# A change to a kernel

A Trainium2 kernel in raw Bass. Each change is traced through the code before it is run; then its result is given, and at the end why.

## The inputs

From the reference program:

~~~python
D_MODEL = 1024
BATCH = 1
SEQ = 512
DEPTH = 2
CHUNK = 64
Q_BLOCK = 128
RMS_EPS = 1e-6
ROPE_THETA = 500000.0
MLA_ROPE_THETA = 10000.0
MACARON_WEIGHT = 0.5
N_MOD = 9
D_FF = 2816
FOX_HEADS = 8
FOX_HD = 64
FOX_GATE_BIAS = 3.0
DSA_HEADS = 8
DSA_HD = 64
DSA_ROT = DSA_HD // 4
IDX_HEADS = 4
IDX_HD = 64
IDX_ROT = IDX_HD // 4
DSA_TOPK_MAX = 256
MLA_HEADS = 8
MLA_NOPE = 128
MLA_ROPE = 64
MLA_V = 128
MLA_Q_LORA = 384
MLA_KV_LORA = 256
MLA_DOWN = MLA_Q_LORA + MLA_KV_LORA + MLA_ROPE
HYB_SIZES = (FOX_HEADS * FOX_HD, FOX_HEADS * FOX_HD, FOX_HEADS * FOX_HD, FOX_HEADS,
             DSA_HEADS * DSA_HD, DSA_HEADS * DSA_HD, DSA_HEADS * DSA_HD,
             IDX_HEADS * IDX_HD, IDX_HEADS, IDX_HD)
HYB_IN = sum(HYB_SIZES)
HYB_OUT = FOX_HEADS * FOX_HD + DSA_HEADS * DSA_HD
N_EVEN = (DEPTH + 1) // 2
N_ODD = DEPTH // 2
D_FF_2 = 4 * D_MODEL
EPS = 1e-6
NEG_BIG = -1e30
M_HEADS = 4
M_DIM = D_MODEL // 16
M_WIDTH = M_HEADS * M_DIM
M_CONV = 4
M_CHUNK = 128
def setup_inputs(seed=0):
    out = dict(first_inputs(seed))
    for name, value in second_inputs(seed + 1).items():
        if name != "x":
            out[name + "_2"] = value
    return out
def setup_inputs(seed=0):
    import zlib
    import numpy as np
    out = dict(_drawn_inputs(seed))
    spreads = {}
    factors = {'norm_g': 5.083,
     'fox_b_f': 3.504,
     'mla_q_norm': 8.0,
     'mla_kv_norm': 8.0,
     'mlstm_norm_g_2': 8.0,
     'diff_q_norm_g_2': 7.515,
     'diff_k_norm_g_2': 7.57,
     'diff_subln_g_2': 4.37,
     'hgrn_lb_param_2': 3.283,
     'hgrn_norm_g_2': 8.0}
    for name, (base, spread) in spreads.items():
        noise = np.random.default_rng([zlib.crc32(name.encode()), seed]).standard_normal(out[name].shape)
        drawn = base * np.exp(spread * noise) if base else spread * noise
        out[name] = __import__('jax').numpy.asarray(drawn.astype(out[name].dtype))
    for name, factor in factors.items():
        out[name] = (out[name] * factor).astype(out[name].dtype)
    return out
~~~

## The kernel

This version passes the check below. Parts that the changes do not touch are left out, as marked.

~~~python
import math
from contextlib import ExitStack
import numpy as np
import concourse.bass as bass
from concourse import mybir
F32 = mybir.dt.float32
F32R = mybir.dt.float32r
I32 = mybir.dt.int32
U32 = mybir.dt.uint32
ALU = mybir.AluOpType
ACT = mybir.ActivationFunctionType
AX = mybir.AxisListType
P = 128
T = 512
NB = T // P
D = 1024
DC = D // P
# ... lines 18 to 39 left out
CONSTS = [("ones", P), ("eps", 1), ("invf16", 1), ("invf64", 1), ("ident", P), ("blk64", P), ("rot16", P),
# ... lines 41 to 89 left out
class Place:
    def __init__(self, eng, sems):
# ... lines 92 to 95 left out
        self.norm = self.sq = self.silu = self.tu = self.ur = 0
        self.rope = self.unit = self.prob = self.head = self.duo = self.slot = 0
        self.cols, self.owed = UP0, False
        self.wo = False
        self.seen = {}
    def got(self, name, n=1):
        self.seen[name] = self.seen.get(name, 0) + n
        self.eng.wait_ge(self.sems(name), self.seen[name])
# ... lines 104 to 114 left out
class Fresh:
    def __init__(self, high, first, late=0, gates=None):
        self.high, self.first, self.late, self.gates = high, first, late, gates
# ... lines 118 to 126 left out
def build(nc, x, small, consts, consts2, pos, adab, w, out):
    with ExitStack() as ctx:
        sems = {}
        def s(name):
            if name not in sems:
                sems[name] = ctx.enter_context(nc.semaphore(name))
            return sems[name]
# ... lines 134 to 144 left out
        wk = sb("wk", [P, 6, T])
        tabs = sb("tabs", [P, 4, T])
        ring = sb("ring", [P, RING, SLAB])
        S = sb("S", [P, 2, T])
# ... lines 149 to 171 left out
        u_hi2 = over("u_hi2", [P, DC, T], "wk")
        kv_high = over("kv_high", [P, 2, T], "wk", 4)
# ... lines 174 to 177 left out
        sqa = wk[:, 3, :]
# ... lines 179 to 186 left out
        XBS = ctx.enter_context(nc.psum_tensor("XB", [P, 4, T], F32))
        XB = [XBS[:, i, :] for i in range(4)]
# ... lines 189 to 222 left out
        OD = [tabs[:, 0:3, :].rearrange("p a b -> p (a b)").rearrange("p (j t) -> p j t", j=2),
              wk[:, 0:3, :].rearrange("p a b -> p (a b)").rearrange("p (j t) -> p j t", j=2)]
        def cc(name, a=0, n=None):
            t, (o, wd) = (cst, COFF[name]) if name in COFF else (cst2, COFF2[name])
            return t[:, o + a:o + (wd if n is None else a + n)]
# ... lines 228 to 230 left out
        def square_home(c, late, second=False):
            if second:
                return tabs[:, 2 + c % 2, :] if c else rt[:, :]
            return sq[:, c % 2, :] if c else rstd[:, :] if late else sqa
        def square_bank(c):
            return XB[2 + c % 2][:, :] if 0 < c < DC - 2 else square_home(c, False)
        def root4(b=0, n=1):
            return st[:, 58 + b:58 + b + n]
        def cum_tile(hh):
            return u[:, hh, :] if hh >= 4 else (rt[:, :], rstd[:, :], tabs[:, 0, :], tabs[:, 1, :])[hh]
# ... lines 241 to 245 left out
        masks = wk[:, 4, 0:2 * P]
# ... lines 247 to 255 left out
        def ones_row(rows, n=T):
            return cc("ones", 0, 1)[rows, :].to_broadcast([rows.stop - rows.start, n])
        def sp_(name, a=0, n=1):
            return sm[:, SOFF[name][0] + a:SOFF[name][0] + a + n]
        def blk(b):
            return slice(b * P, (b + 1) * P)
# ... lines 262 to 278 left out
        for l in range(DEPTH):
            ORDER += [(f"in{l}", 10, DC * 256, 0, 1), (f"inv{l}", 4, DC * 256, 0, 1), (f"wo{l}", 4, DC * 256, 0, 1)]
# ... lines 281 to 391 left out
                pl.ada += n_ada
            for c in range(DC):
                g = GROUPS - DC + c
                sp.wait_ge(s(f"lin_taken{g % 2}"), g // 2 + 1)
                sp.dma_start(out[:, c:c + 1, :], h[:, c:c + 1, :]).then_inc(s("out_stored"), 16)
            sp.wait_ge(s("out_stored"), 16 * DC)
        @block.tensor
        def _(pe):
            pl = Place(pe, s)
            def mm(o, lhsT, rhs, start=True, stop=True):
                return pe.matmul(o, lhsT=lhsT, rhs=rhs, start=start, stop=stop)
            def ada_columns(a, n):
                pe.wait_ge(s("ada_summed"), a + n)
                cols = ada_cols[:, 0:8 * n].rearrange("p (i j) -> p i j", j=4)
                for j in range(4):
                    last = mm(XB[3][32 * j:32 * j + 32, 0:2 * n], quads[:, :], cols[:, :, j])
                last.then_inc(s("ada_col"), 1)
            def linear(name, kind, src, after=None, fresh=None, amid=None):
                n, width, _ = WIDTH[name]
                n_ada = beside(pl, name)
                cut = name in CUT
                def products(o, c, n_c, a, b):
                    passes = ((a[0], b[0]), (a[0], b[1]), (a[1], b[0])) if cut else ((a, b),)
                    for i, (x_, y_) in enumerate(passes):
                        last = mm(o, x_, y_, start=c == 0 and i == 0, stop=c == n_c - 1 and i == len(passes) - 1)
                    return last
                def body(k, it):
                    slab, group = pl.slab + k, pl.group + k
                    slot, p = slab % RING, group % 2
                    if group >= 2:
                        pe.wait_ge(s(f"lin_taken{p}"), at(group // 2, it, RING // 2))
                    if cut:
                        if BESIDE[pl.cut + k]:
                            pe.wait_ge(s("wo_cut"), wo_cuts(pl.cut + k))
                        else:
                            pe.wait_ge(s("w_cut"), at(normal_cuts(pl.cut + k), it, RING))
                        high, rest = w_high(pl.cut + k, width), w_lo[:, slot, 0:width]
                    else:
                        pe.wait_ge(s(f"w_in{slot}"), at(16 * (slab // RING + 1), it, 16))
                    r = ring[:, slot, 0:width]
                    def weights(cols):
                        return (high[:, cols], rest[:, cols]) if cut else r[:, cols]
                    def tokens_of(c, b):
                        return tuple(x_[:, blk(b)] for x_ in src(c)) if cut else src(c)[:, blk(b)]
                    if kind == "down":
                        for c in range(width // P):
                            last = products(LP[p][:, 0, :], c, width // P, weights(blk(c)), src(c))
                    elif kind == "fm" and k == 0 and fresh is not None:
                        n_c = width // 256
                        def cols(c, f):
                            return slice(c * 256 + f * P, c * 256 + f * P + P)
                        for c in range(n_c):
                            pe.wait_ge(s("u_high"), fresh.first + c + 1)
                            for f in range(2):
                                mm(LP[p][:, f, :], high[:, cols(c, f)], fresh.high[:, c, :], start=c == 0, stop=False)
# ... lines 447 to 455 stand in the diff
                            for f in range(2):
                                last = mm(LP[p][:, f, :], high[:, cols(c, f)], u_lo[:, c, :], start=False,
                                          stop=c == n_c - 1)
                    elif kind == "fm":
                        for c in range(width // 256):
                            for f in range(2):
                                last = products(LP[p][:, f, :], c, width // 256,
                                                weights(slice(c * 256 + f * P, c * 256 + f * P + P)), src(c))
                            if amid and c == width // 512 - 1:
                                amid(k)
                    else:
                        for b in range(NB):
                            for c in range(width // 256):
                                last = products(LPF[p][:, b * 256:(b + 1) * 256], c, width // 256,
                                                tokens_of(c, b), weights(slice(c * 256, (c + 1) * 256)))
                    last.then_inc(s("lin_done"), 1)
                    if k == 0 and fresh is not None and fresh.late:
                        spread(fresh.late)
                    if after:
                        after(k)
                slab_loop(pe, n, body, peel=peeled(pl, name, n, n_ada))
                pl.slab += n
                pl.group += n
                pl.ada += n_ada
                if n_ada and kind == "fm":
                    ada_columns(*ada_batch(pl))
                pl.cut += n if cut else 0
            def fill(n, bank=XB[3]):
                for _ in range(n):
                    mm(bank[:, 0:256], cc("ident"), cc("causal", 0, 256))
            def fill_heads(n, times):
# ... lines 487 to 514 stand in the diff
                    for b in range(NB):
                        mm(XB[3][:, blk(b)], first4[:, b:b + 1].to_broadcast([P, P]), cc("ident"))
                for b in range(NB):
                    last = mm(XB[0][:, blk(b)], root4(b).to_broadcast([P, P]), cc("ident"))
                last.then_inc(s("rstd_spread"), 1)
                fill(filled)
            def mixed(name):
                ready = set()
                def src(c):
                    if c not in ready:
                        ready.add(c)
                        pl.got("mix_cut")
                    return mixed_high(name, c), u_lo[:, c, :]
                return src
            def input_of(high):
                def src(c):
                    return high[:, c, :], u_lo[:, c, :]
# ... lines 532 to 538 stand in the diff
                return input_of(high), fresh
            def late_norm(twice=False, gates=None):
                fresh = Fresh(u_hi2, pl.ur, 2 if twice else 1, gates)
                pl.ur += DC
                return input_of(u_hi2), fresh
            def hidden_src(n, per=1):
                first, high, low = pl.low, big_r[:, 0:n, :], big_r[:, n:2 * n, :]
                pl.low += n // per
                used = set()
                def src(c):
                    if c // per not in used:
                        used.add(c // per)
                        pe.wait_ge(s("h_cut"), first + c // per + 1)
                    return high[:, c, :], low[:, c, :]
                return src
            def ffn(up, down):
                src, fresh = norm(u_hi1, up == "gu00")
                linear(up + "a", "fm", src, fresh=fresh)
                linear(down + "a", "down", hidden_src(FC // 2))
                linear(up + "b", "fm", src)
                linear(down + "b", "down", hidden_src(FC // 2))
            def rotate(chunks, weights):
                for i, c in enumerate(chunks):
                    if pl.rope + i >= 2:
                        pe.wait_ge(s("rope_done"), pl.rope + i - 1)
                    mm(XB[1 + (pl.rope + i) % 2][:, :], weights, big[:, c, :]).then_inc(s("rot_done"), 1)
                pl.rope += len(chunks)
            def diff_attention(l, score, val, beside):
                n_units = DIFF_H * NB
                u0, p0, h0 = 2 * l * n_units, pl.prob, pl.head
                for n in range(n_units + 3):
                    if n < n_units:
                        hh, qb = divmod(n, NB)
                        for m in range(2):
                            k = 2 * n + m
                            if k >= 3:
                                pe.wait_ge(s("diff_max"), u0 + k - 2)
                            score(hh, m, qb, XB[k % 3]).then_inc(s("diff_scores"), 1)
                    fill_heads(n, {0: 5, 2: 5, 6: 2, 8: 2, 9: 3, 11: 2, 13: 3, 16: 5, 18: 2}.get(n, 0))
                    beside(n)
                    if 0 <= n - 2 < n_units:
                        i, qb = n - 2, (n - 2) % NB
                        if i:
                            pe.wait_ge(s("pt_done"), p0 + i)
                        pe.wait_ge(s("probs_done"), p0 + i + 1)
                        for b in range(qb + 1):
                            last = pe.transpose(XB[3][:, blk(b)], wk[:, 4 + i % 2, blk(b)], cc("ident"))
                        last.then_inc(s("transposed"), 1)
                    if n >= 3:
                        i = n - 3
                        hh, qb = divmod(i, NB)
                        if qb == 0 and h0 + hh >= 2:
                            pe.wait_ge(s("o_taken"), h0 + hh - 1)
                        pe.wait_ge(s("pt_done"), p0 + i + 1)
                        for b in range(qb + 1):
                            last = mm(LP[0][:, (h0 + hh) % 2, blk(qb)], val(hh, b), ET[:, i % 2, blk(b)],
# ... lines 595 to 598 left out
            def attention(heads, score, val, hd):
# ... lines 600 to 603 left out
                for n in range(n_units + 3):
                    if n < n_units:
                        hh, qb = divmod(n, NB)
# ... lines 607 to 609 left out
                        score(hh, qb, XB[k % 2]).then_inc(s("scores_done"), 1)
# ... lines 611 to 619 left out
                    if n >= 3:
                        i = n - 3
                        hh, qb = divmod(i, NB)
                        k, g = p0 + i, h0 + hh // per
# ... lines 624 to 628 left out
                        o = LP[0][half(hh) if per == 2 else slice(0, P), g % 2, blk(qb)]
                        for b in range(qb + 1):
                            last = mm(o, val(hh, b), ET[:, k % 2, blk(b)], start=b == 0, stop=b == qb)
# ... lines 632 to 636 left out
            for a in range(UP0):
# ... lines 638 to 646 left out
                else:
# ... lines 648 to 650 left out
                    for f in range(2):
                        last = mm(o[:, f:f + 1], ada_acc[:, f * P:(f + 1) * P], cc("ones", 0, 1))
                last.then_inc(s("ada_summed"), 1)
                if a == 5:
                    total_sum()
            ffn("gu00", "dn00")
            pe.wait_ge(s("const_in"), 32)
            src, fresh = norm(u_hi1)
# ... lines 659 to 691 left out
            linear("hyb", "fm", src, after=index_and_rope, fresh=fresh)
# ... lines 693 to 747 left out
            def duo_values(hh, b):
                v, i = (fv, hh) if hh < FOX_H else (dv, hh - FOX_H)
# ... lines 750 to 758 left out
            pl.wo = True
            ffn("gu01", "dn01")
            ffn("gu10", "dn10")
            src, fresh = norm(u_hi1)
# ... lines 763 to 766 left out
            def latent_sums(i, chunks):
# ... lines 768 to 770 left out
                for c in chunks:
                    for b in range(NB):
                        last = mm(XB[3][:, 4 * i + b:4 * i + b + 1], latent_squares(c)[:, blk(b)], cc("ones", 0, 1),
# ... lines 774 to 801 left out
            linear("mlad", "fm", src, fresh=fresh, after=lambda k: latent_sums(0, range(CQ, CQ + 3)) if k == 2 else None)
# ... lines 803 to 806 left out
            def mla_score(hh, qb, bank):
                W = (qb + 1) * P
                mm(bank[:, 0:W], big[:, QN + hh, blk(qb)], big[:, KN + hh, 0:W], stop=False)
                return mm(bank[:, 0:W], big[half(hh), QR + hh // 2, blk(qb)], big[half(hh), KR, 0:W],
                          start=False)
            attention(MLA_H, mla_score, lambda hh, b: mv[hh // 2][:, b, blk(hh % 2)], P)
            pe.wait_ge(s("o_taken"), pl.head)
            linear("mlao", "fm", mixed("mlao"))
            pl.wo = True
            ffn("gu11", "dn11")
            pe.wait_ge(s("gate_cols"), 1)
            for l in range(DEPTH):
                src, fresh = late_norm(twice=l == 0, gates=l)
# ... lines 820 to 884 left out
                linear(f"in{l}", "fm", src, after=lambda k: behind_slab(k + 1), fresh=fresh, amid=lambda k: amid_slab(k + 1))
                linear(f"inv{l}", "tm", src, after=lambda k: level(k + 4))
                def diff_score(hh, m, qb, bank):
                    return mm(bank[:, 0:(qb + 1) * P], big[half(m), AQ + hh, blk(qb)],
                              big[half(m), AK + hh, 0:(qb + 1) * P])
# ... lines 890 to 932 left out
                def spread_gate_rows(heads):
                    for i, hh in enumerate(heads):
                        last = mm(LP[1][:, i, :], cc("ident")[0:4, hh:hh + 1].to_broadcast([4, P]), gate_row(1))
                    last.then_inc(s("g_ready"), 1)
                def beside_maps(n):
                    far_levels(n)
                    if n == 9:
                        pl.got("h_mix")
                        spread_gate_rows((0, 1))
                    if n == 11:
                        pe.wait_ge(s("g_taken"), 2 * l + 1)
                        spread_gate_rows((2, 3))
                    if n == 13:
                        pe.wait_ge(s("g_taken"), 2 * l + 2)
                        pl.got("em_rows")
                        for b in range(NB):
                            last = mm(LP[1][:, 0, 4 * b:4 * b + 4], gate_row(0)[:, blk(b)], cc("ident")[0:4, 0:4])
                        last.then_inc(s("em_cols"), 1)
                    if n == 16:
                        pe.wait_ge(s("em_taken"), l + 1)
                        pl.got("conv_silu", 4)
                        memory_scores(0)
                slab_taken(13)
                fill(4, LP[(first + 13) % 2][:, 0, :])
                pe.wait_ge(s("level_taken"), 16 * (l + 1))
                pl.groups_taken()
                diff_attention(l, diff_score, lambda hh, b: av[:, b, blk(hh)], beside_maps)
                def weighted(n):
                    cp, b = memory_step(n)
                    pe.wait_ge(s("ms_ready"), u0 + n + 1)
                    sn = (S, ET)[n % 2]
                    for j in range(2):
                        hh = 2 * cp + j
                        mm(XB[cp][half(j), b * P:T], xv[:, b, 64 * hh:64 * hh + 64], sn[:, j, 0:T - b * P],
                           start=b == 0, stop=b == NB - 1)
                    for j in range(2):
                        rows = slice(32 * (2 * cp + j), 32 * (2 * cp + j) + 32)
                        last = mm(XB[2][rows, b * P:T], cc("ones", 0, 32), sn[:, j, 0:T - b * P],
                                  start=b == 0, stop=b == NB - 1)
                    last.then_inc(s("m_out"), 1)
                def mix_sum(i, square):
                    for b in range(NB):
                        o = 8 * b + i
                        if i < DIFF_H:
                            last = mm(XB[3][:, o:o + 1], square[:, blk(b)], cc("ones", 0, 1))
                        else:
                            last = mm(XB[3][:, o:o + 2], square[:, blk(b)], selw[:, 6:8])
                    return last
                def mix_spread(i):
                    if i == 0:
                        pl.got("mix_recip")
                    else:
                        pe.wait_ge(s("mix_scaled"), 6 * l + i)
                    for b in range(NB):
                        if i < DIFF_H:
                            last = mm(XB[3][:, blk(b)], mix_col(i, b).to_broadcast([P, P]), cc("ident"))
                        for j in range(2) if i >= DIFF_H else ():
                            last = mm(XB[3][half(j), blk(b)], mix_col(2 * i - 4 + j, b).to_broadcast([P, 64]), cc("ident"))
                    last.then_inc(s("mix_spread"), 1)
# ... lines 992 to 1002 stand in the diff
                    if n < 2 * NB:
                        memory_scores(n)
                    weighted(n - 1)
                    if n >= 4:
                        mix_spread(n - 4)
                mix_spread(5)
                src = mixed(f"wo{l}")
                def out_products(k, chunks):
                    slab, group = pl.slab + k, pl.group + k
                    slot, p = slab % RING, group % 2
                    high, rest = w_high(pl.cut + k, DC * 256), w_lo[:, slot, :]
                    if chunks[0] == 2:
                        pe.wait_ge(s(f"lin_taken{p}"), group // 2)
                        if BESIDE[pl.cut + k]:
                            pe.wait_ge(s("wo_cut"), wo_cuts(pl.cut + k))
                        else:
                            pe.wait_ge(s("w_cut"), normal_cuts(pl.cut + k))
                    for c in chunks:
                        u_high, u_rest = src(c)
                        for f in range(2):
                            o, cols = LP[p][:, f, :], slice(c * 256 + f * P, c * 256 + f * P + P)
                            mm(o, high[:, cols], u_high, start=c == 2, stop=False)
                            mm(o, rest[:, cols], u_high, start=False, stop=False)
                            last = mm(o, high[:, cols], u_rest, start=False, stop=c == 1)
                    if chunks[-1] == 1:
                        last.then_inc(s("lin_done"), 1)
                out_products(0, range(2, 5))
                pl.got("den_copied")
                for b in range(NB):
                    last = pe.transpose(XB[2][:, blk(b)], E[:, 0, blk(b)], cc("ident"))
                last.then_inc(s("den_cols"), 1)
                out_products(0, range(5, DC))
                pl.got("num_squared")
                for b in range(NB):
                    for cp in range(2):
                        o = 4 * b + 2 * cp
                        last = mm(XB[3][:, o:o + 2], Z[:, cp, blk(b)], selw[:, 6:8])
                last.then_inc(s("num_summed"), 1)
                out_products(1, range(2, 6))
                pl.got("num_recip")
                for cp in range(2):
                    for b in range(NB):
                        for j in range(2):
                            last = mm(XB[2 + cp][half(j), blk(b)], mem_col(cp, j, b).to_broadcast([P, 64]), cc("ident"))
                last.then_inc(s("num_spread"), 1)
                out_products(1, range(6, DC))
                out_products(0, range(2))
                out_products(1, range(2))
                for k in (2, 3):
                    out_products(k, (2, 3, 4, 5, 6, 7, 0, 1))
                pl.cut += WIDTH[f"wo{l}"][0]
                pl.slab += WIDTH[f"wo{l}"][0]
                pl.group += WIDTH[f"wo{l}"][0]
                pl.wo = True
                src, fresh = late_norm()
                for part in "ab":
                    linear(f"up{l}{part}", "fm", src, fresh=fresh if part == "a" else None)
                    linear(f"down{l}{part}", "down", hidden_src(16, 2))
        @block.scalar
        def _(act):
# ... lines 1063 to 1111 left out
            def late_chunk(c, gains, twice):
# ... lines 1113 to 1115 left out
                f(square_home(c, True), h[:, c, :], ACT.Square).then_inc(s("h_squared"), 1)
                if twice:
                    if c >= 3:
                        act.wait_ge(s("second_added"), c - 2)
                    f(square_home(c, True, True), h[:, c, :], ACT.Square, scale=sp_("final_g", c)).then_inc(s("seconds"), 1)
            def final_chunk(k):
                if k < DC - 2:
                    g = pl.group + k
                    act.wait_ge(s(f"lin_taken{g % 2}"), g // 2 + 1)
                    if k == 0:
                        act.wait_ge(s("total_ready"), pl.seen.get("total_ready", 0))
                        pl.got("gain_ready")
                    late_chunk(k, gain, True)
            def late_rms(gains, per=1, cut_at=(7,), twice=False):
                act.wait_ge(s("total_ready"), pl.seen.get("total_ready", 0))
# ... lines 1131 to 1139 left out
                pl.got("total_ready")
                if pl.norm:
                    act.wait_ge(s("rstd_ready"), pl.norm)
                f(rt4, XB[1][:, 0:NB], ACT.Sqrt, scale=1.0 / D, bias=cc("eps")).then_inc(s("rt_ready"), 1)
                pl.norm += 1
# ... lines 1145 to 1147 left out
            def hrms(per=1, cut_at=(7,)):
                if pl.norm:
                    act.wait_ge(s("total_ready"), pl.seen.get("total_ready", 0))
                for c in range(DC):
# ... lines 1152 to 1159 left out
                    f(square_bank(c) if per == 2 else square_home(c, False), h[:, c, :], ACT.Square)\
                        .then_inc(s("h_squared"), 1)
# ... lines 1162 to 1164 left out
                pl.got("total_ready")
                if pl.norm:
                    act.wait_ge(s("rstd_ready"), pl.norm)
                f(rt4, XB[1][:, 0:NB], ACT.Sqrt, scale=1.0 / D, bias=cc("eps")).then_inc(s("rt_ready"), 1)
                pl.norm += 1
# ... lines 1170 to 1344 left out
            for l in range(DEPTH):
# ... lines 1346 to 1419 left out
                def memory_exp(n):
# ... lines 1421 to 1424 left out
                    for j in range(2):
                        hh = 2 * cp + j
                        f(E[:, 2 * (n % 2) + j, 0:T - b * P], Z[:, hh, b * P:T], ACT.Exp,
                          bias=tokw[:, 4 * b + hh:4 * b + hh + 1]).then_inc(s("me_done"), 1)
                def beside_maps(n):
                    if n == 9:
                        pl.got("h_mix")
                        f(tabs[:, 0:2, :], u[:, 6:8, :], ACT.Square).then_inc(s("mix_squared"), 1)
                        square_head(0, wk[:, 0, :])
# ... lines 1434 to 1436 left out
                    if n == 13:
                        square_head(1, wk[:, 1, :])
                    if n == 16:
                        square_head(2, wk[:, 2, :])
# ... lines 1441 to 1447 left out
                for n in range(2, 2 * NB):
# ... lines 1449 to 1453 left out
                    if n >= 5:
                        act.wait_ge(s("mix_scaled"), 6 * l + n - 4)
                        high_mixed(f"wo{l}", n - 3)
                high_quarter(pl.cut + 1, 3)
                act.wait_ge(s("mix_scaled"), 6 * l + 4)
                high_mixed(f"wo{l}", 5)
                for i in (4, 5):
                    pl.got("h_gated")
                    high_mixed(f"wo{l}", 2 + i)
# ... lines 1463 to 1470 left out
                high_mixed(f"wo{l}", 0, 2)
                pl.slab += WIDTH[f"wo{l}"][0]
                pl.group += WIDTH[f"wo{l}"][0]
                pl.cut += WIDTH[f"wo{l}"][0]
                late_rms(sp_("norm2", l * DC, DC), 2, (4, 6))
                for part in "ab":
                    g0 = pl.group
                    pl.low += 8
                    def square(k, it):
# ... lines 1480 to 1482 left out
                    layer(f"up{l}{part}", square)
                    layer(f"down{l}{part}", last=part == "b")
        @block.gpsimd
        def _(gp):
# ... lines 1487 to 1523 left out
            def late_square(c, twice):
                gp.wait_ge(s("h_squared"), pl.seen.get("h_squared", 0) + c + 1)
                o = square_home(0, True)
                gp.tensor_tensor(o, o, square_home(c, True), ALU.add).then_inc(s("sq_added"), 1)
                pl.got("sq_added")
                if twice:
                    gp.wait_ge(s("seconds"), c + 1)
                    o = square_home(0, True, True)
                    gp.tensor_tensor(o, o, square_home(c, True, True), ALU.add).then_inc(s("second_added"), 1)
                    pl.got("second_added")
            def late_squares(cut_at=(7,), twice=False):
                for c in range(DC - 2 if twice else 1, DC):
                    if c == DC - 1:
                        gp.nop().then_inc(s("squares_summed"), 1)
                        if twice:
                            gp.nop().then_inc(s("seconds_summed"), 1)
# ... lines 1540 to 1545 left out
                pl.passed("h_squared", DC)
                for q in range(len(cut_at), 2):
                    rest(pl.cut + q)
            def squares(cut_at=(7,)):
                h0 = pl.seen.get("h_squared", 0)
                for c in range(1, DC):
                    if c == DC - 1:
                        gp.nop().then_inc(s("squares_summed"), 1)
# ... lines 1554 to 1558 left out
                    gp.wait_ge(s("h_squared"), h0 + c + 1)
                    gp.tensor_tensor(sqa, sqa, sq[:, c % 2, :], ALU.add).then_inc(s("sq_added"), 1)
                    pl.got("sq_added")
                pl.passed("h_squared", DC)
            def weights_only():
                rest(pl.cut)
                rest(pl.cut + 1)
                pl.passed("h_squared", DC)
# ... lines 1567 to 1607 left out
            def key_turn(k):
                if k == 2:
                    turn((KR,), tabs[:, 3, :], wk[:, 2:4, :])
            def query_turns(k):
                if k % 2 == 0:
                    turn((QR + k, QR + k + 1), tabs[:, 3, :], wk[:, 2:4, :])
# ... lines 1614 to 1620 left out
            for l in range(DEPTH):
# ... lines 1622 to 1645 left out
                layer(f"wo{l}", last=True)
# ... lines 1647 to 1651 left out
        def _(dve):
# ... lines 1653 to 1713 left out
            def root_total():
                dve.wait_ge(s("rt_ready"), pl.norm + 1)
                pl.norm += 1
# ... lines 1717 to 1727 left out
            def add_squares(chunks, late):
                h0, a0, o = pl.seen.get("h_squared", 0), pl.seen.get("sq_added", 0), square_home(0, late)
                for c in chunks:
                    dve.wait_ge(s("h_squared"), h0 + c + 1)
                    tt(o, o, square_home(c, True) if late else square_bank(c), ALU.add).then_inc(s("sq_added"), 1)
                    dve.wait_ge(s("sq_added"), a0 + c)
            def squares_before(k, late):
                if k:
                    add_squares(range(max(1, 2 * k - 2), 2 * k), late)
                if k == WO_N - 1:
                    dve.nop().then_inc(s("squares_summed"), 1)
            def norm_passed(adds=DC - 2):
                pl.passed("h_squared", DC)
                pl.passed("sq_added", adds)
            def scale_in(dst, gains, high=None, shift=None, rooted=False):
                norm_passed(DC - 3 if pl.wo else DC - 2)
                pl.wo = False
# ... lines 1745 to 1759 left out
            def late_input(gains, twice=False):
                norm_passed(DC - 3 if pl.wo else DC - 2)
                pl.wo = False
# ... lines 1763 to 1766 left out
                dve.wait_ge(s("rt_ready"), pl.norm + 1)
                pl.norm += 1
# ... lines 1769 to 1826 left out
            def second_block_constants():
# ... lines 1828 to 1833 left out
                link(dve.tensor_copy(selw[:, 21:22], cc("ones", 0, 1)))
# ... lines 1835 to 1899 left out
            def residual(l, j, name):
# ... lines 1901 to 1907 left out
                pl.wo = True
# ... lines 1909 to 1930 left out
            def diff_attention(l, dst, lam, beside):
# ... lines 1932 to 1936 left out
                for n in range(n_units + 3):
# ... lines 1938 to 1948 left out
                    if 1 <= n <= n_units:
# ... lines 1950 to 1953 left out
                        link(ts(wk[:, 3, 0:W], E[:, e + 1, 0:W], stat[:, e + 1, 3:4], lam, ALU.mult, ALU.mult))
                        if i >= 2:
                            dve.wait_ge(s("transposed"), p0 + i - 1)
                        stt(wk[:, 4 + i % 2, 0:W], E[:, e, 0:W], stat[:, e, 3:4], wk[:, 3, 0:W],
# ... lines 1958 to 2061 left out
            def select(r, parts=(0, 1, 2)):
                qb, i = 1 + r // (TOPK // 8), r % (TOPK // 8)
                W, sc = (qb + 1) * P, select_tile(qb)
                work, eq = tmpf[:, 1152:1152 + W], wk[:, 0, 0:W] if qb == 3 else tmpf[:, 1664:1664 + W]
# ... lines 2066 to 2121 left out
            def gate_tile(hh, qb, W):
                if qb == 0:
                    dve.wait_ge(s("cum_taken"), hh + 1)
                return cum_tile(hh)[:, 0:W]
            def duo_bias(hh, qb, W):
                if hh < FOX_H:
                    return gate_tile(hh, qb, W)
# ... lines 2129 to 2164 left out
            def queries_taken(k, it, p):
# ... lines 2166 to 2171 left out
                if k == 2:
                    turn((KR,), tabs[:, 2, :], wk[:, 2:4, :])
                if k == 2:
                    latent_copy(1, RKV)
            def keys_taken(k, it, p):
                keys(k, it, p)
                if k % 2 == 0:
                    turn((QR + k, QR + k + 1), tabs[:, 2, :], wk[:, 2:4, :])
# ... lines 2180 to 2197 left out
            for l in range(DEPTH):
# ... lines 2199 to 2248 left out
                def qk_scale(i):
                    pl.got("qk_spread")
                    c = AQ + i
                    tt(big[:, c, :], big[:, c, :], XB[0 if i in (5, 7) else 3][:, :], ALU.mult)\
                        .then_inc(s("qk_scaled"), 1)
# ... lines 2254 to 2262 left out
                        ins = ts(big[:, SP + cp, :], big[:, SP + cp, :], st[:, 38 + c:39 + c], None, ALU.mult)
                    ins.then_inc(s("h_k"), 1)
                def recurrence_sums():
                    pl.got("h_lnf")
                    for cp in range(2):
                        link(dve.tensor_tensor_scan(big[:, HF + cp, :], ones_row(slice(0, P)), big[:, 22 + cp, :], 0.0,
                                                    ALU.mult, ALU.add))
                def exponents(step):
                    b, p = 1 << (step - 1), 2 * (step % 2)
                    Bv, X = (t.rearrange("p c (j i b) -> p (c j) i b", i=2, b=b)
                             for t in (big[:, HF:HF + 2, :], Z[:, p:p + 2, :]))
                    ref = Bv[:, :, 0, b - 1:b].to_broadcast([P, T // b, b])
                    tt(X[:, :, 0, :], ref, Bv[:, :, 0, :], ALU.subtract)
                    tt(X[:, :, 1, :], Bv[:, :, 1, :], ref, ALU.subtract).then_inc(s("x_ready"), 1)
                def take_level(step):
                    for cp in range(2):
                        k = 2 * (8 * l + step) + cp
                        dve.wait_ge(s("level_mm"), k + 1)
                        ad, bk = (t[:, 2 * cp:2 * cp + 2, :].rearrange("p j (b t) -> p (j b) t", b=NB) for t in (AD, XBS))
                        m = cc("levels", step * P, P).unsqueeze(1).to_broadcast([P, 2 * NB, P])
                        if step == 0:
                            ins = tt(ad, m, bk, ALU.mult)
                        else:
                            dve.wait_ge(s("level_taken"), k - 1)
                            ins = dve.copy_predicated(ad, m.bitcast(U32), bk)
                        ins.then_inc(s("level_taken"), 1)
                def conv(c):
                    if c >= 2:
                        pl.got("conv_silu")
                    y, xx = big[:, 24 + c % 2, :], big[:, XQ + c, :]
                    tap = [sp_("conv", (l * 4 + c) * 4 + i) for i in range(4)]
                    link(ts(y, xx, tap[3], None, ALU.mult))
                    for d in (1, 2, 3):
                        ins = stt(y[:, d:T], xx[:, 0:T - d], tap[3 - d], y[:, d:T], ALU.mult, ALU.add)
                        if d < 3:
                            link(ins)
                    ins.then_inc(s("conv_raw"), 1)
                def in_taken(k, it, p):
                    c = 2 * IN_ORDER[k]
                    k += 1
                    if k >= 5:
                        tt(big[:, c:c + 2, :], LP[p][:, :, :], over_two(R), ALU.mult).then_inc(s(f"lin_taken{p}"), 1)
                    def scale_stream(chunks):
                        for i in chunks if l == 0 else ():
                            stt(h[:, i, :], h[:, i, :], sp_("final_g", i), XB[3][:, :], ALU.mult, ALU.mult)
                    if k == 1:
                        gates_scaled()
                        turn_qk(1)
                        scale_stream(range(5))
                    if k == 2:
                        scale_stream(range(5, DC))
                        turn_qk(2)
                        qk_recip(0)
                    if k == 3:
                        turn_qk(3)
                        gates_begin()
# ... lines 2319 to 2326 stand in the diff
                        qk_scale(3)
                        gates_end()
                    if k == 6:
                        qk_scale(4)
                        qk_scale(5)
                        recurrence_sums()
                        exponents(1)
                        qk_scale(6)
                        qk_scale(7)
                        pl.got("a_cols")
                        dve.tensor_copy(tokw[:, :], XB[1][:, 0:16]).then_inc(s("a_taken"), 1)
                    if k >= 7:
                        take_level(k - 7)
                        exponents(k - 5)
                    if k >= 8:
                        conv(k - 8)
                values = [xv[:, :, :], av[:, :, 0:256], av[:, :, 256:512], hv[:, :, :]]
                per_token = root4(0, NB).unsqueeze(2).to_broadcast([P, NB, 256])
                def values_taken(k, it, p):
                    if k == 1:
                        pl.got("conv_silu", 2)
                    tt(values[k], LPF[p].rearrange("p (t c) -> p t c", c=256), per_token, ALU.mult)\
                        .then_inc(s(f"lin_taken{p}"), 1)
                    take_level(k + 4)
                    if k < 4:
                        exponents(k + 6)
                    if k == 0:
                        conv(3)
                def far_taken(n):
                    if n == 1:
                        pl.got("far_mm")
                        for cp in range(2):
                            o = OD[cp].rearrange("p j (i t) -> p j i t", t=P)[:, :, 0:6:5, :]
                            i = LP[1][:, :, 256 * cp:256 * cp + 256].rearrange("p j (i t) -> p j i t", t=P)
                            ins = dve.tensor_copy(o, i)
                        ins.then_inc(s("far_taken"), 1)
                    if n in (3, 5):
                        pl.got("far_mm")
                        dve.tensor_copy(OD[(n - 3) // 2][:, :, P:640], LP[1][:, :, :]).then_inc(s("far_taken"), 1)
                    if n == 8:
                        pl.got("h_out")
                        dve.tensor_copy(u[:, 6:8, :], LP[1][:, :, :]).then_inc(s("h_mix"), 1)
                take(f"in{l}", in_taken)
                take(f"inv{l}", values_taken)
                u0 = l * 2 * NB
                def gate_diagonal(n):
                    cp, b = memory_step(n)
                    if n >= 2:
                        dve.wait_ge(s("me_done"), 2 * (u0 + n - 1))
                    g = Z[:, 2 * cp:2 * cp + 2, blk(b)]
                    tt(g, g, cc("tri").unsqueeze(1).to_broadcast([P, 2, P]), ALU.add).then_inc(s("g_diag"), 1)
                def memory_weights(n):
                    W = T - memory_step(n)[1] * P
                    dve.wait_ge(s("me_done"), 2 * (u0 + n + 1))
                    dve.wait_ge(s("mqk_done"), u0 + n + 1)
# ... lines 2382 to 2408 left out
                for n in range(1, 2 * NB + 1):
# ... lines 2410 to 2419 left out
                    if n >= 6:
                        rest_mixed(f"wo{l}", n - 4)
                mix_scale(5)
                for c in (5, 6, 7):
                    rest_mixed(f"wo{l}", c)
# ... lines 2425 to 2443 left out
                take(f"wo{l}", add2, lambda k: squares_before(k, True))
                pl.wo = True
                late_input(sp_("norm2", l * DC, DC))
                def square(k, it, p):
# ... lines 2448 to 2456 left out
                for part in "ab":
                    take(f"up{l}{part}", square)
# ... lines 2459 to 2462 left out
def _const_table(lam):
# ... lines 2464 to 2472 left out
    put("ones", np.ones((P, P)))
# ... lines 2474 to 2505 left out
    cos, sin = np.ones((64, T)), np.zeros((64, T))
# ... lines 2507 to 2525 left out
def kernel(**inp):
# ... lines 2527 to 2573 left out
    for l in range(DEPTH):
# ... lines 2575 to 2579 left out
        W[f"wo{l}"] = _fm(a["w_out_2"][l])
# ... lines 2581 to 2602 left out
    got = r.results[0]["out"]
    return np.ascontiguousarray(got.transpose(1, 0, 2).reshape(D, T).T)[None]
~~~

## The check

Each version is built for the chip and then run in the instruction-level simulator with its race detector on. The run must end, and the outputs must be finite and agree with the reference within bounds. A version can fail by a data race, a semaphore race, a deadlock, NaN or inf, wrong values, a read of memory that it has not written, or a refusal by the build. The simulator fills memory that was never written with NaN and refuses most reads of bytes that still belong to an earlier tile. The race detector takes semaphore waits and drains, with what follows from them, as order. Queue order serves between TensorE's matmuls and transposes, except in the row-tile case below; on another engine it does not order a compute instruction's write after an earlier compute instruction's read, whatever the distance. It also counts as data races, when nothing orders them, two engines on one PSUM bank and 32-partition quadrant, reads included; two matmuls from different row tiles of one tiling mode into one bank and quadrant; and two Pool instructions in which different Q7 cores both read or both write the same 16 partitions, the cores being counted from each operand's start partition. A wait on an engine's compute instruction covers its earlier compute instructions. Most reads of SBUF or PSUM bytes last written under another tensor's name are refused, padding included.

## Change 1, to the kernel above

~~~diff
--- before.py
+++ after.py
@@ -447,9 +447,9 @@
                                 mm(LP[p][:, f, :], rest[:, cols(c, f)], fresh.high[:, c, :], start=False, stop=False)
                             if fresh.gates is not None:
                                 mm(XB[2][:, :], gate_weights(fresh.gates, c), fresh.high[:, c, :], start=c == 0, stop=False)
-                        if fresh.late:
-                            total_sum(fresh.late)
                         for c in range(n_c):
+                            if fresh.late:
+                                late_sum(fresh.late, c)
                             pe.wait_ge(s("u_ready"), fresh.first + c + 1)
                             if fresh.gates is not None:
                                 mm(XB[2][:, :], gate_weights(fresh.gates, c), u_lo[:, c, :], start=False, stop=c == n_c - 1)
@@ -487,28 +487,49 @@
                 if times and pl.head + n // NB > 1:
                     pe.wait_ge(s("o_taken"), pl.head + n // NB - 1)
                 fill(times, LP[0][:, (pl.head + n // NB) % 2, :])
-            def total_sum(late=0, filled=0):
+            def sum_squares(square, i=0, start=False, stop=False):
+                for b in range(NB):
+                    last = mm(XB[1][:, 4 * i + b:4 * i + b + 1], square[:, blk(b)], cc("ones", 0, 1),
+                              start=b == 0 and start, stop=b == NB - 1 and stop)
+                return last
+            def total_sum(filled=0):
                 if pl.norm:
                     pe.wait_ge(s("rt_ready"), pl.norm)
-                for i in range(2 if late == 2 else 1):
-                    pl.got("seconds_summed" if i else "squares_summed")
-                    for b in range(NB):
-                        mm(XB[1][:, 4 * i + b:4 * i + b + 1], square_home(0, late, i)[:, blk(b)], cc("ones", 0, 1),
-                           start=b == 0 and i == 0, stop=False)
+                pl.got("squares_summed")
+                sum_squares(square_home(0, 0), start=True)
                 fill(min(filled, 2))
                 if pl.wo:
                     pl.got("h_squared", DC - 1)
-                    for b in range(NB):
-                        mm(XB[1][:, b:b + 1], square_home(DC - 2, late)[:, blk(b)], cc("ones", 0, 1), start=False, stop=False)
-                for i in range(2 if late == 2 else 1):
-                    pl.got("seconds" if i else "h_squared", 1 if pl.wo else DC)
-                    for b in range(NB):
-                        last = mm(XB[1][:, 4 * i + b:4 * i + b + 1], square_home(DC - 1, late, i)[:, blk(b)],
-                                  cc("ones", 0, 1), start=False, stop=b == NB - 1 and i == (late == 2))
-                last.then_inc(s("total_ready"), 1)
+                    sum_squares(square_home(DC - 2, 0))
+                    fill(min(filled, 1))
+                pl.got("h_squared", 1 if pl.wo else DC)
+                sum_squares(square_home(DC - 1, 0), stop=True).then_inc(s("total_ready"), 1)
                 pl.norm += 1
                 pl.wo = False
                 fill(min(filled, 2))
+            def late_sum(late, c):
+                if c == 0:
+                    pe.wait_ge(s("rt_ready"), pl.norm)
+                    pl.got("squares_summed")
+                    sum_squares(square_home(0, late), start=True)
+                if late == 2 and c == 2:
+                    pl.got("seconds_summed")
+                    sum_squares(square_home(0, late, True), 1)
+                if late == 2 and c == 4:
+                    pl.got("h_squared", DC)
+                    sum_squares(square_home(DC - 1, late))
+                if pl.wo and c == 2:
+                    pl.got("h_squared", DC - 1)
+                    sum_squares(square_home(DC - 2, late))
+                if late == 1 and c == 4:
+                    pl.got("h_squared", 1 if pl.wo else DC)
+                    sum_squares(square_home(DC - 1, late), stop=True).then_inc(s("total_ready"), 1)
+                if late == 2 and c == 6:
+                    pl.got("seconds", DC)
+                    sum_squares(square_home(DC - 1, late, True), 1, stop=True).then_inc(s("total_ready"), 1)
+                if c == DC - 1:
+                    pl.norm += 1
+                    pl.wo = False
             def spread(late=0, filled=0):
                 pe.wait_ge(s("rstd_ready"), pl.norm)
                 if late == 2:
@@ -532,7 +553,7 @@
                 return src
             def norm(high, summed=False):
                 if not summed:
-                    total_sum(filled=4)
+                    total_sum(4)
                     spread(filled=4)
                 fresh = Fresh(high, pl.ur)
                 pl.ur += DC
@@ -992,11 +1013,12 @@
                 pl.got("mix_squared", 4)
                 for cp in range(2):
                     mix_sum(4 + 2 * cp, tabs[:, cp, :])
-                for hh in range(3):
-                    mix_sum(hh, wk[:, hh, :])
                 pe.wait_ge(s("o_taken"), pl.head)
                 memory_scores(1)
+                for hh in range(2):
+                    mix_sum(hh, wk[:, hh, :])
                 weighted(0)
+                mix_sum(2, wk[:, 2, :])
                 pl.got("mix_squared")
                 mix_sum(3, tabs[:, 2, :]).then_inc(s("mix_summed"), 1)
                 for n in range(2, 2 * NB + 1):
@@ -2319,8 +2341,8 @@
                     if k == 4:
                         qk_scale(0)
                         turn_qk(4)
+                        qk_scale(1)
                         qk_recip(1)
-                        qk_scale(1)
                     if k == 5:
                         qk_scale(2)
                         recurrence_gates()
~~~

### Trace

**Step 1. The hunks.**
- Hunk 1: the block call `total_sum(fresh.late)` is replaced by `late_sum(fresh.late, c)` inside the low-part loop. It touches XB[1], LP[p], XB[2] and waits on `u_ready`.
- Hunk 2: `sum_squares` and `late_sum` are new, and `total_sum` loses its late branch and gains `fill(min(filled, 1))`. It touches XB[1], XB[3], `squares_summed`, `seconds_summed`, `h_squared`, `seconds`, `total_ready`, `pl.norm` and `pl.wo`.
- Hunk 3: `norm` calls `total_sum(4)`.
- Hunk 4: `mix_sum(0..2)` moves behind `memory_scores(1)`, the third behind `weighted(0)`. It touches XB[3] and wk[:, 0:3].
- Hunk 5: on VectorE at k == 4, `qk_recip(1)` moves behind `qk_scale(1)`.

**Step 2. Do the late counts still add up?**
First use: l = 0, late = 2. `pl.wo = True` stands before `ffn("gu11", "dn11")`, whose `norm` runs `total_sum`, which ends with `pl.wo = False`. So `pl.wo` is False here.

The trips are:
- c=0: rt_ready, `squares_summed`, columns 0..3.
- c=2: `seconds_summed`, columns 4..7.
- c=4: `h_squared` +8, columns 0..3.
- c=6: `seconds` +8, columns 4..7 and `total_ready`.
- c=7: `pl.norm += 1`.

Second use: `late_norm()` after wo0, late = 1, `pl.wo` True.
- c=0: `squares_summed`.
- c=2: `h_squared` +7, reading chunk 6.
- c=4: `h_squared` +1, reading chunk 7, then `total_ready`.
- c=7: `pl.wo = False`.

Third use: l = 1, late = 1, `pl.wo` False. It adds 8 at c=4. Each use gives exactly eight squares and one `total_ready`, as the removed code did. For `in0` the width is `DC * 256`, so n_c = 8 and c = 7 is reached. The `up` widths are left out; eight fresh chunks are counted by `pl.ur += DC`.

**Step 3. Does XB[1] accumulate correctly?**
The first matmul has `start=b == 0 and start`, so at c=0, b=0 the bits of the whole bank are cleared and column 0 is written. Columns 1..3 find clear bits and overwrite. Columns 4..7 at c=2 also find clear bits, and no later matmul to XB[1] has start. The Trainium skill's PSUM page states this: a matmul without the first flag overwrites where the bit is clear and adds where it is set.

Between those trips PE writes LP[p] and XB[2] only. Their starts clear their own banks. The sum therefore survives the interleaving. The operands are all 128 partitions deep, so no row tiles differ.

**Step 4. Can another engine meet XB[1] in the longer window?**
The visible reader is ScalarE's `f(rt4, XB[1][:, 0:NB], ACT.Sqrt, ...)`, after `pl.got("total_ready")`. That increment is on the last matmul into the bank, at c=4 or c=6. The c=0 wait `pe.wait_ge(s("rt_ready"), pl.norm)` covers that reader's previous read. The opening write comes later than before, never earlier. No conflict shows.

**Step 5. Can the interleaving deadlock?**
PE now waits for `u_ready` of chunks 0..5 before it gives `total_ready` at c=6. A circle would need those chunks to depend on rt_ready. In `late_input`, four unseen lines follow `pl.wo = False` and precede `dve.wait_ge(s("rt_ready"), pl.norm + 1)`. The late input is used unscaled: `values_taken` multiplies by `per_token` and `in_taken` by `over_two(R)` afterwards. So the chunks need not have the root. The producing lines of `u_ready` are left out, but the printed structure places no root wait in front of them.

ScalarE's squares of this norm precede its `pl.got("total_ready")`. Pool's `squares_summed` needs squares, not this norm's root. No printed edge closes a circle.

**Step 6. Are the square buffers kept until the later reads?**
Chunk 6 lies in sq[:, 0, :], chunk 7 in sq[:, 1, :], the running sums in rstd and rt, and the last second in tabs[:, 3, :]. `late_rms` and `hrms` wait on `total_ready` before writing the next squares. tabs[:, 3, :] is rewritten by the root path, behind rt_ready and so behind `total_ready`. That increment still follows every read. `spread(fresh.late)` comes after the loop, with `pl.norm` already raised, so its `rstd_ready` target is right.

**Step 7. `total_sum` and the added fill.**
For non-late norms, `square_home(0, 0)` is sqa, as 0 is false. The early call `total_sum()` has filled = 0. The new `fill(min(filled, 1))` writes XB[3][:, 0:256]. XB[3] holds squares of chunks 1, 3, 5 by `square_bank`. VectorE reads the last of these before its `squares_summed` nop, since `add_squares` ends in `dve.wait_ge(s("sq_added"), a0 + c)`. PE has taken `squares_summed` earlier. Chunks 6 and 7 use `sq`. The fill meets nobody. `total_sum(4)` binds to `filled`.

**Step 8. The moved `mix_sum` calls.**
Their source wk[:, 0:3] is written by `square_head(0..2)`, and PE holds `pl.got("mix_squared", 4)` before them. Each writes columns `8 * b + hh` of XB[3] with start and stop, so no partial sum is exposed. `weighted(0)` writes XB[cp] and XB[2], leaving XB[3] alone. `memory_scores` is left out; its n = 0 call runs at n == 16 of the maps, while XB[0..2] hold scores and XB[3] transposes, which leaves LP.

Could wk[:, 2, :] be overwritten before its later read? The signal for the sums, `mix_summed`, still comes after all of them on `mix_sum(3)`. `high_mixed` for n >= 5 waits on `mix_scaled`, downstream of the spread. ScalarE's weight cuts in lines 1441 to 1453 are left out, so their destination is not shown. Nothing printed writes wk[:, 0:3] in between.

Is there a circle? `weighted(0)` waited for `ms_ready` before `mix_summed` in the old order too, so no new dependence appears.

**Step 9. `qk_scale(1)` in front of `qk_recip(1)`.**
`qk_scale(1)` waits for a second `qk_spread`. Would PE need the second reciprocal for it? `turn_qk(1)` and `turn_qk(2)` precede `qk_recip(0)`, and `turn_qk(3)` and `turn_qk(4)` precede `qk_recip(1)`. Eight chunks over four turns give two each, so the first reciprocal serves chunks 0..3 and the second 4..7. `qk_scale(1)` needs the first. PE's wait lies in lines 820 to 884, left out. If it took the second reciprocal before spread 1, VectorE and PE would lock. The grouping speaks against that.

For bank order, scale 1 reads XB[3] behind its own spread, and the `qk_scaled` increments keep their order.

**Step 10. Weighing.**
No certain fault appears. The remaining risks are the unseen place of PE's second `qk_recip` wait (deadlock) and an unseen writer of wk[:, 2, :]. The riskiest new access is the XB[1] sum held open across the low-part loop; `total_ready` on its last matmul closes it. The forecast is that the version will pass.

Verdict before the run: it passes the check (chance of passing: 73 in 100).

### Result

The version passed the check.

## Why change 1 passed

A near version failed with a data race:

~~~text
RaceCondition: Single-core race (core 0)
READ(tabs_53) without proper synchronization with prior op WRITE(tabs_53) which is Activation instruction #639, but this READ is only synchronized with Activation instructions through #638.
Prior Instruction I-16812 : ACT Activation wait:S[second_added]>=5 out=[dt.float32@tabs_53_set+1536:[[2048, 128], [1, 512]]] in=[dt.float32@h_49_set+3584:[[4096, 128], [1, 512]], 0, dt.float32@sm_61_set+55:[[152, 128], [1, 1]], 0] func=ActivationFunctionType.Square  update:S[seconds]++1
[cut]
~~~

From that version to this one:

~~~diff
--- before.py
+++ after.py
@@ -526,5 +526,5 @@
                     sum_squares(square_home(DC - 1, late), stop=True).then_inc(s("total_ready"), 1)
                 if late == 2 and c == 6:
-                    pl.got("seconds")
+                    pl.got("seconds", DC)
                     sum_squares(square_home(DC - 1, late, True), 1, stop=True).then_inc(s("total_ready"), 1)
                 if c == DC - 1:
~~~

The easiest place to break is the second sum's last square. ScalarE writes it with `f(square_home(c, True, True), h[:, c, :], ACT.Square, ...)`; at c = 7 that is `tabs[:, 3, :]`. PE reads the same bytes at c == 6 through `square_home(DC - 1, late, True)`.

`seconds` rises once per chunk, eight times in all, so only `pl.got("seconds", DC)` waits for the eighth. The removed code also asked for `DC` whenever `pl.wo` was false.

The near version had `pl.got("seconds")`, a wait for 1, which the first chunk meets. The message names the write as `tabs_53_set+1536` from `h_49_set+3584`, that is 3 × 512 and 7 × 512: row 3, chunk 7. It waits for `second_added` >= 5, which is c - 2.

The reader's line is cut, but the one line that differs is PE's: PE was ordered only through #638. That is likely chunk 7's first square, covered by `pl.got("h_squared", DC)` at c == 4; the second square comes right after it. `seconds_summed` cannot help, since Pool gives it at `c == DC - 1` with no printed wait on the last second, which PE adds itself.

The rule is the check's own: waits and what follows from them give order. The XB[1] sum also holds: one start, clear bits overwritten afterwards, as the PSUM page states, and `total_ready` on the last matmul.

The trace in hindsight. Step 2 decided it: it counts `seconds` +8 at c=6, the very count the near version lacked. Step 6 places the last second in tabs[:, 3, :] but never joins the two, and step 10 named the XB[1] sum as the riskiest access.

Step 4 is false in "The opening write comes later than before": `total_sum(fresh.late)` stood directly before the loop, and `late_sum` at c == 0 opens it, so the first write keeps its place; only later sums moved.

Steps 5, 8 and 9 rested partly on left-out lines: the producers of `u_ready`, `memory_scores` with ScalarE's cuts, and PE's wait for the second reciprocal. The pass settles these doubts for the simulator: no deadlock and no reported overwrite. Behaviour on a chip was not run.

To carry over. When a sum is split into steps with separate waits, check that the wait before the last buffer's read counts every increment of that semaphore up to the write of those bytes; a wait on a neighbouring semaphore from the same engine may stop one instruction short.
